# A change to a kernel

A Trainium2 kernel in Tile. Each change is traced through the code before it is run; then its result is given, and at the end why.

## The inputs

From the reference program:

~~~python
D_MODEL = 1024
BATCH = 1
SEQ = 256
DEPTH = 1
GRID_W = 64
CTX_LEN = 256
RMS_EPS = 1e-6
D_MIX = 2 * D_MODEL
HEAD_DIM = 64
SSD_WIDTH = D_MIX // 2
SSD_HEADS = SSD_WIDTH // HEAD_DIM
SSD_GROUPS = 4
SSD_HPG = SSD_HEADS // SSD_GROUPS
SSD_STATE = 128
SSD_CONV = 5
SSD_CHUNK = 128
SSD_CONV_DIM = SSD_WIDTH + 2 * SSD_GROUPS * SSD_STATE
HY_WIDTH = D_MIX - SSD_WIDTH
HY_HEADS = HY_WIDTH // HEAD_DIM
HY_ORDER = 2
HY_SHORT = 3
HY_EMB = 33
HY_BANDS = (HY_EMB - 1) // 2
HY_HIDDEN = 64
HY_TARGET = 1e-2
HY_FAST_DECAY = 0.3
HY_SLOW_DECAY = 1.5
HY_MAX_DECAY = math.log(HY_TARGET) / HY_FAST_DECAY
HY_MIN_DECAY = math.log(HY_TARGET) / HY_SLOW_DECAY
PEER_HEADS = 8
PEER_KEYS = 128
PEER_EXPERTS = PEER_KEYS * PEER_KEYS
PEER_TOPK = 16
PEER_DKEY = 256
PEER_BLOCK = 128
OFF_XBC = SSD_WIDTH
OFF_DT = OFF_XBC + SSD_CONV_DIM
OFF_HY = OFF_DT + 2 * SSD_HEADS
D_IN_PROJ = OFF_HY + (HY_ORDER + 1) * HY_WIDTH
DEPTH_2 = 2
CHUNK = 64
D_MIX_2 = D_MODEL
A_HEADS = 6
A_HEAD_DIM = 64
def setup_inputs(seed=0):
    out = dict(first_inputs(seed))
    for name, value in second_inputs(seed + 1).items():
        if name != "x":
            out[name + "_2"] = value
    return out
def setup_inputs(seed=0):
    import zlib
    import numpy as np
    out = dict(_drawn_inputs(seed))
    spreads = {}
    factors = {'ssd_d': 3.331,
     'ssd_norm': 3.019,
     'a_w_up_2': 7.981,
     'a_ln_b_2': 3.832,
     'a_v_down_2': 4.089,
     'a_v_up_2': 4.314,
     'c_ln_g_2': 3.414,
     'c_ln_b_2': 12.549}
    for name, (base, spread) in spreads.items():
        noise = np.random.default_rng([zlib.crc32(name.encode()), seed]).standard_normal(out[name].shape)
        drawn = base * np.exp(spread * noise) if base else spread * noise
        out[name] = jnp.asarray(drawn.astype(out[name].dtype))
    for name, factor in factors.items():
        out[name] = (out[name] * factor).astype(out[name].dtype)
    return out
~~~

## The kernel

This version passes the check below. Parts that the changes do not touch are left out, as marked.

~~~python
from contextlib import ExitStack
import math
import numpy as np
import concourse.bass as bass
import concourse.tile as tile
from concourse import mybir
F32 = mybir.dt.float32
F32R = mybir.dt.float32r
U32 = mybir.dt.uint32
I32 = mybir.dt.int32
AF = mybir.ActivationFunctionType
ALU = mybir.AluOpType
AX = mybir.AxisListType
PSUM = bass.MemoryType.PSUM
P = 128
T = 256
D = 1024
# ... lines 18 to 20 left out
def _pad(a):
    a = np.asarray(a, np.float32)
    out = np.zeros((P, a.shape[1]), np.float32)
    out[: a.shape[0]] = a
    return out
class Pack:
    def __init__(self):
        self.parts, self.at, self.n = [], {}, 0
    def add(self, name, a):
        a = np.asarray(a, np.float32)
        self.at[name] = (self.n, a.shape[1])
        self.n += a.shape[1]
        self.parts.append(a)
    def array(self):
        return np.ascontiguousarray(np.concatenate(self.parts, axis=1))
# ... lines 36 to 38 left out
def constants():
# ... lines 40 to 42 left out
    tri = [np.eye(P), s <= t, s < t, s >= t, s > t, np.ones((P, P)),
           np.broadcast_to(s % 32 == 0, (P, P)), (s // 64) == (t // 64)]
    out["k_tri"] = np.concatenate([np.asarray(a, np.float32) for a in tri], axis=1)
    L = T
    m, f = np.arange(P)[:, None], np.arange(P)[None, :] + 0.5
    ang = [2 * np.pi * f * (2 * m + par) / (2 * L) for par in range(2)]
# ... lines 49 to 62 left out
TRI = {"id": 0, "le": 1, "lt": 2, "ge": 3, "gt": 4, "one": 5, "sel": 6, "b64": 7}
def pack_first(x):
    pk = Pack()
# ... lines 66 to 75 left out
    pk.add("dt_bias", _pad(x["ssd_dt_bias"][0].reshape(32, 1)))
    pk.add("w1", _pad(x["hy_w1"][0]))
    pk.add("w2", _pad(x["hy_w2"][0]))
    pk.add("b1", _pad(x["hy_b1"][0][:, None]))
    pk.add("b2", _pad(x["hy_b2"][0][:, None]))
    pk.add("freq", _pad(x["hy_sin_freq"][0].T))
    rw = Pack()
    row = lambda v: np.asarray(v, np.float32).reshape(1, -1)
    rw.add("a_log", row(x["ssd_a_log"][0]))
    rw.add("filt_bias", row(x["hy_filt_bias"][0]))
    rw.add("g1b", row(x["b_mod"][0][2048:3072]))
    rw.add("g2b", row(x["b_mod"][0][5120:6144]))
    rw.add("final_norm", row(x["final_norm"]))
    return pk, rw
def host_first(x):
# ... lines 91 to 93 left out
    out["w_mod"] = np.ascontiguousarray(
        x["w_mod"][0].reshape(4, 2, P, 12, 512).transpose(3, 0, 2, 1, 4)).reshape(12, 4, P, 1024)
    w = x["w_in"][0]
    out["w_in"] = _blocks(np.concatenate([w[:, :3072], w[:, 3104:]], axis=1)).reshape(48, P, 1024)
    out["w_dt"] = np.ascontiguousarray(w[:, 3072:3104].reshape(8, P, 32).transpose(1, 0, 2)).reshape(P, 256)
# ... lines 99 to 101 left out
def weave(*gens):
    due = [0.0] * len(gens)
    left = set(range(len(gens)))
    while left:
        for i, (g, rate) in enumerate(gens):
# ... lines 107 to 111 left out
def chain(*gens):
    for g in gens:
        yield from g
def blend(main, side, n_main, n_side):
    done = 0
    for i, _ in enumerate(main):
# ... lines 118 to 120 left out
    for _ in side:
# ... lines 122 to 130 left out
class K:
    def __init__(self, ctx, tc, ins, pk_at, rw_at, dbg=None):
        self.ctx, self.tc, self.nc, self.ins = ctx, tc, tc.nc, ins
        self.pk_at, self.rw_at = pk_at, rw_at
        self.dbg = dbg
        self.more, self.turn_f, self.turn_h = None, 0, 0
        pool = lambda **k: ctx.enter_context(tc.tile_pool(**k))
        self.const = pool(name="const", bufs=1)
# ... lines 139 to 141 left out
        nc = self.nc
        npk = ins["pk"].shape[1]
        self.pk_t = self.const.tile([P, npk], F32, name="pk_t")
        nc.sync.dma_start(self.pk_t, ins["pk"])
        self.tri_t = self.const.tile([P, 8 * P], F32, name="tri")
        nc.sync.dma_start(self.tri_t, ins["k_tri"])
        self.rows = self.const.tile([P, D], F32, name="rows")
# ... lines 149 to 155 stand in the diff
        return self.tri_t[:, i * P:(i + 1) * P]
    def pk(self, name, i=0, n=1, parts=P):
        o = self.pk_at[name][0] + i
        return self.pk_t[:parts, o:o + n]
    def row(self, name, i=0, n=None, parts=P):
        o, w = self.rw_at[name]
        n = w if n is None else n
        return self.ins["rw"][0:1, o + i:o + i + n].to_broadcast([parts, n])
    def next_gain(self):
        n = next(self.gains, None)
        if n is not None:
            self.nc.sync.dma_start(self.rows, self.row(n))
    def show(self, name, ap):
        if self.dbg is not None and name in self.dbg:
            self.nc.sync.dma_start(self.dbg[name], ap)
    def split(self, src, wh, wl):
        nc = self.nc
        nc.scalar.copy(wh, src)
        nc.vector.tensor_tensor(wl, src, wh.bitcast(F32), ALU.subtract)
# ... lines 175 to 207 left out
    def rows_product(self, po, blocks, first, last):
        for tb in range(2):
            ts_ = slice(tb * P, (tb + 1) * P)
            for i, (ah, al, wh, wl) in enumerate(blocks):
                for nh in range(2):
                    ns = slice(nh * 512, (nh + 1) * 512)
                    self.mm3(po[tb * 2 + nh], ah[:, ts_], al[:, ts_], wh[:, ns], wl[:, ns], first and i == 0, last and i == len(blocks) - 1)
    def rstd_small(self, out, ss, n, eps_imm=1e-6):
        nc = self.nc
        k = ss.shape[1]
        nc.vector.tensor_scalar(out, ss, 1.0 / n, eps_imm, ALU.mult, ALU.add)
        nc.gpsimd.tensor_tensor(out, out, self.mhalf[:, :k], ALU.pow)
    def rstd(self, pst, groups, n, heads=1, eps=1e-6, floor=None):
        nc = self.nc
        c, ng = groups[0][0].shape[0], len(groups)
        ones = self.tri("one")[:c, 0:1] if heads == 1 else self.tri("b64")[:, 0:P:64]
        m = ng * 2 * heads
        pss = pst([P, 4], "pss")
        for g, terms in enumerate(groups):
            for t in range(2):
                o = (g * 2 + t) * heads
                for i, v in enumerate(terms):
                    nc.tensor.matmul(pss[:, o:o + heads], v[:, t * P:(t + 1) * P], ones, start=i == 0, stop=i == len(terms) - 1)
        r = self.small.tile([P, 4], F32, name="r4", tag="r4", bufs=2)
        if floor is None:
            nc.vector.tensor_scalar(r[:, :m], pss[:, :m], 1.0 / n, eps, ALU.mult, ALU.add)
        else:
            nc.vector.tensor_scalar(r[:, :m], pss[:, :m], floor, None, ALU.max)
        nc.gpsimd.tensor_tensor(r[:, :m], r[:, :m], self.mhalf[:, :m], ALU.pow)
        out = pst([P, ng, T], "prs")
        w = c // heads
        for g in range(ng):
            for t in range(2):
                for h in range(heads):
                    o = (g * 2 + t) * heads + h
                    nc.tensor.matmul(out[h * w:(h + 1) * w, g, t * P:(t + 1) * P], r[:, o:o + 1].to_broadcast([P, w]), self.tri("id"),
                                     start=True, stop=True)
        return out[:c]
    def sin(self, out, a, tmp):
        nc = self.nc
        M = 12582912.0
        nc.vector.tensor_scalar(tmp, a, 1.0 / (2 * math.pi), M, ALU.mult, ALU.add)
        nc.vector.tensor_scalar(tmp, tmp, M, None, ALU.subtract)
        C1 = 6.28125
        C2 = float(np.float32(2 * math.pi - C1))
        C3 = 2 * math.pi - C1 - C2
        nc.vector.scalar_tensor_tensor(a, tmp, -C1, a, ALU.mult, ALU.add)
        nc.vector.scalar_tensor_tensor(a, tmp, -C2, a, ALU.mult, ALU.add)
        nc.vector.scalar_tensor_tensor(a, tmp, -C3, a, ALU.mult, ALU.add)
        nc.vector.tensor_scalar(a, a, 3.1415925, -3.1415925, ALU.min, ALU.max)
        nc.scalar.activation(out, a, AF.Sin)
def rms_rows(k, pool, x):
    nc = k.nc
    xn = pool.tile([P, D], F32, name="xn", tag="xn", bufs=2)
    ss = k.small.tile([P, 1], F32, name="ss", tag="ss", bufs=4)
    nc.scalar.activation(xn, x, AF.Square, accum_out=ss)
# ... lines 264 to 270 left out
        pt = pst([P, 4, P], "pt")
        for j in range(4):
            nc.tensor.transpose(pt[:, j, :], src[:, (b0 + j) * P:(b0 + j + 1) * P], k.tri("id"))
# ... lines 274 to 291 left out
class Phase1:
    def __init__(self, k, x_t):
        self.k, self.x_t = k, x_t
        nc, ins = k.nc, k.ins
# ... lines 296 to 329 left out
    def pst(self, shape, name, tag="m"):
        return self.ps.tile(shape, F32, name=name, tag=tag, bufs=2)
# ... lines 332 to 338 left out
    def mod_chunk(self, nb):
        k, nc = self.k, self.k.nc
        pm = self.pst([P, 512], "pm", "pj")
# ... lines 342 to 419 left out
    def decays(self):
        k, nc, pst = self.k, self.k.nc, self.pst
# ... lines 422 to 436 left out
            nc.tensor.transpose(pd4[:, b, :], dtT[:, b * P:(b + 1) * P], k.tri("id")[:32, :32])
# ... lines 438 to 449 left out
        pr = pst([16, 2, T], "pr")
# ... lines 451 to 467 left out
        for i, (c, dr, _) in enumerate(self.combos[:6]):
            nc.vector.tensor_tensor(wst[:, i, :], wst[:, i, :], dt[:, c, dr * 16:dr * 16 + 16], ALU.mult)
    def t4(self, shape, name):
        return self.s.tile(shape, F32, name=name, tag="t4", bufs=3)
    def t2(self, shape, name):
        return self.s.tile(shape, F32, name=name, tag="t2", bufs=6)
    def t1(self, shape, name):
        return self.s.tile(shape, F32, name=name, tag="t1", bufs=4)
    def ahead(self, shape, name, size):
        return self.s.tile(shape, F32, name=name, tag="p%d" % size, bufs=2)
# ... lines 478 to 495 left out
    def ssd_group(self, g):
        k, nc, pst, dt, wst = self.k, self.k.nc, self.pst, self.dt, self.wst
        BT, xsT, CT, sz = self.pre
        bt = self.t2([P, 4, P], "bt")
        pt = pst([P, 4, P], "pbt")
        for b in range(4):
            nc.tensor.transpose(pt[:, b, :], BT.rearrange("p j t -> p (j t)")[:, b * P:(b + 1) * P], k.tri("id"))
# ... lines 503 to 508 left out
                    nc.tensor.transpose(pt[:, j, i, :], xsT[:, i].rearrange("p j t -> p (j t)")[:, (b + j) * P:(b + j + 1) * P], k.tri("id"))
# ... lines 510 to 513 left out
        bc = lambda ap: ap[:, :, None].to_broadcast([P, 4, 64])
# ... lines 515 to 538 left out
        for c in range(2):
            cs = slice(c * P, (c + 1) * P)
# ... lines 541 to 545 left out
        for i in range(2):
            Ms, Cs = [], []
            for dr in range(2):
                pR = pst([P, 2, 2, P], "pR", "x")
                h0 = 4 * g + 2 * i
                for j in range(2):
                    nc.tensor.matmul(pR[:, j], k.tri("id")[:16, h0 + j:h0 + j + 1].to_broadcast([16, P]), self.csr[:, dr, :], start=True, stop=True)
# ... lines 553 to 564 left out
            py = pst([P, 2, P], "py", "acc")
# ... lines 566 to 577 left out
            sq = self.t1([P, T], "sq")
# ... lines 579 to 585 left out
    def filters(self, w):
        k, nc, ins, pst = self.k, self.k.nc, self.k.ins, self.pst
# ... lines 588 to 593 left out
        for i, (wn, bn, kk) in enumerate((("w1", "b1", 33), ("w2", "b2", 64))):
# ... lines 595 to 597 left out
            nc.vector.tensor_scalar(a, ph, k.pk(bn, 0, 1, 64), k.pk("freq", i, 1, 64), ALU.add, ALU.mult)
            tmp = w.tile([64, T], F32, name="hb")
# ... lines 600 to 603 left out
        for nh in range(2):
            dec = w.tile([P, 2, 512], F32, name="dec")
            nc.sync.dma_start(dec, ins["k_decay"].rearrange("p (b n) -> p b n", b=2)[:, :, nh * 512:nh * 512 + 512])
            for q in range(2):
                cs = slice(nh * 512, (nh + 1) * 512)
# ... lines 609 to 645 left out
    def hyena_group(self, g):
        k, nc, pst, dft = self.k, self.k.nc, self.pst, self.dft
        uT = self.pre
        cs = slice(g * 256, g * 256 + 256)
        z = uT[0]
        for q in range(2):
# ... lines 652 to 655 left out
                    nc.tensor.transpose(pt[:, tb, i], z[:, i, tb::2], k.tri("id"))
# ... lines 657 to 680 left out
            py = pst([P, 2, 2, P], "pyh")
# ... lines 682 to 696 left out
            sq = self.t2([P, 2, T], "hsq")
# ... lines 698 to 735 left out
    def tile(self, shape, dtype, name, n=2):
        size = 1
        for x in shape[1:]:
            size *= x
        i = self.turn.get(name, 0)
        self.turn[name] = (i + 1) % n
        if (name, i) not in self.have:
            assert self.o + size <= self.v.shape[1]
            self.have[name, i] = self.o
            self.o += size
        o = self.have[name, i]
        v = self.v[:, o:o + size]
        if dtype != F32:
            v = v.bitcast(dtype)
        dims = " ".join("abcde"[:len(shape) - 1])
        return v.rearrange("p (%s) -> p %s" % (dims, dims), **dict(zip("abcde", shape[1:]))) if len(shape) > 2 else v
class Phase2:
    def __init__(self, k, x_t, s2, b2, g2):
        self.k, self.x_t = k, x_t
        nc, ins, tc = k.nc, k.ins, k.tc
# ... lines 756 to 778 left out
    def pst(self, shape, name, tag="m"):
        return self.ps.tile(shape, F32, name=name, tag=tag, bufs={"pj": 2, "m": 2, "acc": 4}[tag])
    def norm(self, x_t, s2, b2):
        k, nc = self.k, self.k.nc
        for b in range(2):
            ss = k.small.tile([P, 1], F32, name="ss", tag="ss", bufs=4)
# ... lines 785 to 802 left out
    def select(self):
# ... lines 804 to 809 left out
        for h in range(8):
            for s in range(2):
                pq = self.pst([P, 512], "pq", "pj")[:, :T]
# ... lines 813 to 884 left out
                nc.tensor.transpose(pt[:, j], v.rearrange("p h k -> p (h k)"), k.tri("id"))
# ... lines 886 to 901 left out
    def gates(self):
        k, nc, t = self.k, self.k.nc, self.t
        places = Carve(self.A, 112, P)
        for t0 in range(0, T, 4):
# ... lines 906 to 920 left out
            nc.scalar.copy(part[:, :, t0 % 16:t0 % 16 + 4].rearrange("p e t -> p t e"), pg)
# ... lines 922 to 947 left out
    def finish(self, g2):
        k, nc, x_t = self.k, self.k.nc, self.x_t
        for tb in range(2):
# ... lines 951 to 953 left out
            for nh in range(2):
                ns = slice(nh * 512, (nh + 1) * 512)
# ... lines 956 to 959 left out
            ss = k.small.tile([P, 1], F32, name="ss", tag="ss", bufs=4)
            nc.scalar.activation(x1, y, AF.Square, accum_out=ss)
            r = k.small.tile([P, 1], F32, name="rs", tag="rs", bufs=4)
            k.rstd_small(r, ss, D)
            fn = k.stream.tile([P, D], F32, name="fn", tag="wf", bufs=4)
            nc.sync.dma_start(fn, k.row("final_norm"))
            nc.vector.scalar_tensor_tensor(x_t[:, tb], y, r, fn, ALU.mult, ALU.mult)
SQ = math.exp(-0.5)
NH = 6
def constants_second():
    i = np.arange(P)
    out = {}
    lev = []
    for j in range(7):
        n = 1 << j
# ... lines 975 to 989 stand in the diff
    out["k_attn"] = np.concatenate(m, axis=1).astype(np.float32)
    j = np.arange(P)
    rows = [j, j % 32] + [np.where(j // 32 % 2 == h, j % 32, -4096) for h in range(2)]
    out["k_rows"] = np.ascontiguousarray(np.broadcast_to(np.concatenate(rows).astype(np.float32), (P, 4 * P)))
    return out
def pack_second(x, l, pk, rw):
    g = lambda n: x[n + "_2"][l]
    add = lambda n, a: pk.add("%s.%d" % (n, l), a)
    for n in ("shift_mu", "a_a0", "a_k_k", "a_k_a", "a_ln_g", "a_ln_b", "b_q_norm_g",
# ... lines 999 to 1010 stand in the diff
def host_second(x):
    out = {"positions": x["positions_2"], "a_v_up": x["a_v_up_2"][0]}
    kr = lambda w: np.concatenate([np.zeros((D, 64), np.float32), w[:, 1664:1696], np.zeros((D, 32), np.float32)], axis=1)
    for l in range(2):
        w = x["w_in_2"][l]
        out["w_in2.%d" % l] = _blocks(np.concatenate([w[:, :1664], kr(w), w[:, 1696:]], axis=1)).reshape(18, P, 1024)
        out["w_out2.%d" % l] = x["w_out_2"][l]
        out["a_up.%d" % l] = np.concatenate([x[n + "_2"][l] for n in ("a_w_up", "a_a_up", "a_g_up")], axis=0)
        out["w_uq.%d" % l] = np.ascontiguousarray(x["b_w_uq_2"][l].reshape(2, P, 576).transpose(1, 0, 2)).reshape(P, 1152)
        out["w_ukv.%d" % l] = np.ascontiguousarray(x["b_w_ukv_2"][l].reshape(P, 6, 2, 64).transpose(0, 2, 1, 3)).reshape(P, 768)
        out["w_s.%d" % l] = np.ascontiguousarray(x["c_w_s_2"][l].transpose(2, 0, 1)).reshape(P, 512)
    for n in ("gate", "up"):
        out["d_" + n] = _blocks(x["dense_w_%s_2" % n][0]).reshape(22, P, 1024)
        out["m_" + n] = np.ascontiguousarray(
# ... lines 1025 to 1027 left out
    out["router"] = np.ascontiguousarray(x["moe_router_2"][0].reshape(8, P, 8).transpose(1, 0, 2)).reshape(P, 64)
    return out
class Phase3:
    def __init__(self, k, x_t, l, shared):
        self.k, self.x_t, self.l, self.sh = k, x_t, l, shared
        nc, ins, tc = k.nc, k.ins, k.tc
# ... lines 1034 to 1043 left out
    def pst(self, shape, name, tag="m"):
        return self.ps.tile(shape, F32, name=name, tag="a" if tag == "m" else tag, bufs=2)
    def pk(self, name, i=0, n=1, parts=P):
        return self.k.pk("%s.%d" % (name, self.l), i, n, parts)
    def t(self, shape, name, tag=None):
        return self.m.tile(shape, F32, name=name, tag=tag or name, bufs=1)
    def norm(self, rows_out=None):
        k, nc, gain = self.k, self.k.nc, self.k.rows
        for b in range(2):
            ss = k.small.tile([P, 1], F32, name="ss", tag="ss", bufs=4)
            xn = k.stream.tile([P, D], F32, name="xn", tag="wf", bufs=4)
            nc.scalar.activation(xn, self.x_t[:, b], AF.Square, accum_out=ss)
            r = k.small.tile([P, 1], F32, name="rs", tag="rs", bufs=4)
            k.rstd_small(r, ss, D)
            for half in (slice(0, 512), slice(512, 1024)):
                nc.vector.scalar_tensor_tensor(xn[:, half], self.x_t[:, b, half], r, gain[:, half], ALU.mult, ALU.mult)
            def evac(b0, pt, b=b):
                at = slice(b0, b0 + 4), slice(b * P, (b + 1) * P)
# ... lines 1062 to 1078 left out
    def sums(self, tag, terms, ones, name="pn"):
        nc = self.k.nc
        pn = self.pst([P, T], name, tag)
        for i, v in enumerate(terms):
            nc.tensor.matmul(pn, self.k.tri(ones), v, start=i == 0, stop=i == len(terms) - 1)
        return pn
    def rwkv_pre(self):
        k, nc, l, t = self.k, self.k.nc, self.l, self.t
        pst = lambda shape, name: self.pst(shape, name, "a")
# ... lines 1088 to 1094 left out
        nc.sync.dma_start(w0, k.row("a_w0.%d" % l))
# ... lines 1096 to 1104 left out
        for c in range(2):
            pq = pst([P, 384], "pq")
            nc.tensor.matmul(pq, lo[0:32, c * P:(c + 1) * P], self.up[0:32], start=True, stop=True)
            nc.vector.tensor_tensor(qt[:, c], pq, w0, ALU.add)
# ... lines 1109 to 1116 left out
    def rwkv_pair(self, b, slot):
        k, nc, l, sh = self.k, self.k.nc, self.l, self.sh
        t = lambda shape, name: self.m.tile(shape, F32, name=name, tag="%s_%d" % (name, slot))
        pst = lambda shape, name: self.pst(shape, name, "r%d" % slot)
        sums = lambda terms, ones: self.sums("r%d" % slot, terms, ones)
        lev, up, lo = sh["lev"], self.up, self.lo
        cs = slice(b * P, (b + 1) * P)
# ... lines 1124 to 1128 left out
        nc.tensor.matmul(pa, up[32:64, cs], lo[32:64], start=True, stop=True)
        nc.scalar.activation(ba, pa, AF.Sigmoid, bias=self.pk("a_a0", b))
        pg = pst([P, T], "pg")
        nc.tensor.matmul(pg, up[64:128, cs], lo[64:128], start=True, stop=True)
        nc.scalar.copy(g, pg)
        yield
        sq = t([P, T], "sq")
        nrm = t([P, T], "nrm")
        nc.vector.tensor_scalar(kap, kk, self.pk("a_k_k", b), None, ALU.mult)
        nc.scalar.activation(sq, kap, AF.Square)
        pr = k.rstd(pst, [[sq]], 1.0, heads=2, floor=1e-24)
        nc.vector.tensor_tensor(kap, kap, pr[:, 0], ALU.mult)
# ... lines 1141 to 1146 left out
        if l == 0:
            self.shifted(6 + b, v)
            nc.sync.dma_start(sh["v_first"][:, b], v)
        else:
            pu = pst([P, T], "pu")
            nc.tensor.matmul(pu, self.vu[:, cs], self.vd, start=True, stop=True)
            nc.scalar.activation(nrm, pu, AF.Sigmoid, bias=self.pk("a_v0", b))
            va = self.v_all[:, b]
            nc.sync.dma_start(v, sh["v_first"][:, b])
            nc.vector.tensor_tensor(v, v, va, ALU.subtract)
# ... lines 1157 to 1161 left out
        for c in range(2):
            nc.tensor.matmul(qc[:, c].rearrange("p i t -> p (i t)"), self.qt[:, c, cs], le_lt, start=True, stop=True)
# ... lines 1164 to 1167 left out
        KR = t([P, 2, 2, P], "KR")
        BK = t([P, 2, 2, P], "BK")
        E3 = t([P, 2, P], "sq")
        for c in range(2):
            nc.scalar.activation(KR[:, c], qc[:, c], AF.Exp, bias=hm[:, c:c + 1], scale=-SQ)
            nc.scalar.activation(E3[:, c], qc[:, c, 0], AF.Exp, bias=nhm[:, c:c + 1], scale=SQ)
        nc.vector.tensor_tensor(BK[:, :, 0], E3, c2(ba), ALU.mult)
        nc.vector.tensor_tensor(KR[:, :, 1], KR[:, :, 1], c2(kap), ALU.mult)
        nc.vector.tensor_tensor(KR[:, :, 0], KR[:, :, 0], c2(r), ALU.mult)
        nc.vector.tensor_tensor(BK[:, :, 1], E3, c2(kk), ALU.mult)
        yield
# ... lines 1179 to 1204 stand in the diff
            B, Y = t([P, 4, P], "B"), t([P, 4, P], "Y")
            nc.gpsimd.tensor_tensor(B, AT, lev[:, n + 1][:, None].to_broadcast([P, 4, P]), ALU.mult)
            pY = pst([P, 4, P], "pY")
            for i in range(4):
                nc.tensor.matmul(pY[:, i], B[:, i], X[:, i], start=True, stop=True)
            nc.scalar.copy(Y, pY)
            yield
            pXT = pst([P, 4, P], "pXT")
            for i in range(4):
                nc.tensor.matmul(pXT[:, i], Y[:, i], XT[:, i], start=True, stop=True)
            if n < 6:
                pX = pst([P, 4, P], "pX")
                for i in range(4):
# ... lines 1218 to 1225 stand in the diff
                    nc.tensor.transpose(pt[:, i], s, k.tri("id"))
                nc.scalar.copy(tok, pt)
            yield
# ... lines 1229 to 1241 stand in the diff
                nc.tensor.matmul(pU[:, j], XT[:, 2 * j + c], R[:, j], start=True, stop=True)
            nc.vector.tensor_scalar(U[:, c], pU, -1.0, None, ALU.mult)
# ... lines 1244 to 1262 stand in the diff
        sq = t([P, T], "sq")
        nc.scalar.activation(sq, yT, AF.Square)
        yield
        rs = k.rstd(pst, [[sq]], 64.0, heads=2, eps=64e-5)
        nc.vector.scalar_tensor_tensor(yT, yT, self.pk("a_ln_g", b), rs[:, 0], ALU.mult, ALU.mult)
        yield
        nc.vector.scalar_tensor_tensor(kk, r, self.pk("a_r_k", b), kk, ALU.mult, ALU.mult)
        pb = sums([kk], "b64")
        nc.vector.tensor_tensor(v, pb, v, ALU.mult)
        nc.vector.scalar_tensor_tensor(yT, yT, self.pk("a_ln_b", b), v, ALU.add, ALU.add)
        nc.vector.tensor_tensor(self.oT[:, b], yT, g, ALU.mult)
        self.done.add("pair%d" % b)
        yield
    def mla(self):
        k, nc, l, t = self.k, self.k.nc, self.l, self.t
        pst = lambda shape, name: self.pst(shape, name, "a")
        sums = lambda terms, ones: self.sums("a", terms, ones)
        win = k.ins["w_in2.%d" % l]
        self.wq = t([P, 2, 576], "w_uq")
        nc.sync.dma_start(self.wq, k.ins["w_uq.%d" % l].rearrange("p (b n) -> p b n", b=2))
        self.wkv = t([P, 768], "w_ukv")
        nc.sync.dma_start(self.wkv, k.ins["w_ukv.%d" % l])
        self.cq = cq = t([P, 2, T], "cq")
        sq = t([P, 2, T], "msq")
        for b in range(2):
            nc.scalar.copy(cq[:, b], self.product(win[10 + b]))
            yield
        self.ck = ck = t([P, T], "ck")
        nc.scalar.copy(ck, self.product(win[12]))
        yield
        nc.scalar.activation(sq, cq, AF.Square)
        r = k.rstd(pst, [[sq[:, 0], sq[:, 1]]], 256.0)[:, 0]
        for b in range(2):
            nc.vector.scalar_tensor_tensor(cq[:, b], cq[:, b], self.pk("b_q_norm_g", b), r, ALU.mult, ALU.mult)
        yield
        self.kr = kr = t([P, T], "kr")
        nc.scalar.copy(kr[64:96], self.product(win[13])[64:96])
        yield
        nc.scalar.activation(sq[:, 0], ck, AF.Square)
        r = k.rstd(pst, [[sq[:, 0]]], 128.0)[:, 0]
        nc.vector.scalar_tensor_tensor(ck, ck, self.pk("b_kv_norm_g", 0), r, ALU.mult, ALU.mult)
        yield
        self.vt = vt = t([P, 2, 384], "vt")
        for c in range(2):
            pv = pst([P, 384], "pvt")
# ... lines 1308 to 1313 stand in the diff
                for g in list(heads):
                    try:
                        next(g)
                    except StopIteration:
                        heads.remove(g)
                yield
        oT = self.oT[:, 3:6]
        sq = t([P, 3, T], "w_ukv")
        nc.scalar.activation(sq, oT, AF.Square)
        r = k.rstd(pst, [[sq[:, b] for b in range(3)]], 384.0)[:, 0]
# ... lines 1324 to 1358 stand in the diff
        sc = 1.0 / math.sqrt(96.0)
        psc = pst([P, 2, T], "psc")
        for qb in range(2):
            n = (qb + 1) * P
            nc.tensor.matmul(psc[:, qb, :n], qk[:, 0, qb * P:(qb + 1) * P], qk[:, 1, :n], start=True, stop=True)
        for qb in range(2):
            n = (qb + 1) * P
            nc.vector.tensor_tensor(p[:, qb, :n], psc[:, qb, :n], sh["attn"][:, qb, :n], ALU.add)
            nc.vector.tensor_reduce(mx[:, qb:qb + 1], p[:, qb, :n], AX.X, ALU.max)
# ... lines 1368 to 1376 left out
        pt = pst([P, 2, 2, P], "ptp")
        for qb in range(2):
            for kb in range(qb + 1):
                nc.tensor.transpose(pt[:, qb, kb], p[:, qb, kb * P:(kb + 1) * P], k.tri("id"))
        nc.scalar.copy(pT[:, 0, 0], pt[:, 0, 0])
        nc.scalar.copy(pT[:, 1], pt[:, 1])
        yield
        po = pst([P, 2, P], "po")
        hp = slice(64 * (h % 2), 64 * (h % 2) + 64)
        for qb in range(2):
            for kb in range(qb + 1):
                nc.tensor.matmul(po[hp, qb], vt[:, kb, h * 64:(h + 1) * 64], pT[:, qb, kb], start=kb == 0, stop=kb == qb)
        nc.scalar.copy(self.oT[hp, 3 + h // 2], po[hp].rearrange("p q t -> p (q t)"))
        yield
    def gmlp(self):
        k, nc, l, t = self.k, self.k.nc, self.l, self.t
        pst = lambda shape, name: self.pst(shape, name, "a")
        sums = lambda terms, ones: self.sums("a", terms, ones)
        win = k.ins["w_in2.%d" % l]
        ws = t([P, 4, P], "w_s", "pT_h1")
        nc.sync.dma_start(ws, k.ins["w_s.%d" % l].rearrange("p (g t) -> p g t", g=4))
        nc.vector.tensor_tensor(ws, ws, k.tri("le")[:, None].to_broadcast([P, 4, P]), ALU.mult)
# ... lines 1399 to 1405 stand in the diff
        for i in range(2):
            nc.scalar.activation(u[:, i], self.product(win[14 + i]), AF.Gelu)
            yield
        pm = sums([v[:, 0], v[:, 1]], "one")
        for i in range(2):
            nc.vector.scalar_tensor_tensor(v[:, i], pm, -1.0 / 256, v[:, i], ALU.mult, ALU.add)
        sq = t([P, 2, T], "gsq", "pT_h0")
        nc.scalar.activation(sq, v, AF.Square)
        yield
        r = k.rstd(pst, [[sq[:, 0], sq[:, 1]]], 256.0)[:, 0]
# ... lines 1416 to 1419 left out
        vt = t([P, 2, T], "gsq", "pT_h0")
        pt = pst([P, 2, 2, P], "pgv")
        for n in range(2):
            for i in range(2):
                nc.tensor.transpose(pt[:, n, i], v[:, i, n * P:(n + 1) * P], k.tri("id"))
        nc.scalar.copy(vt, pt.rearrange("p n i c -> p n (i c)"))
        yield
        o = self.oT[:, 6:8]
        for i in range(2):
            py = pst([P, 2, P], "pgy")
            for n in range(2):
                for j in range(2):
                    g = 2 * i + j
                    nc.tensor.matmul(py[64 * j:64 * j + 64, n], vt[:, n, g * 64:(g + 1) * 64], ws[:, g], start=True, stop=True)
            ov = o[:, i].rearrange("p (n t) -> p n t", n=2)
            nc.vector.tensor_tensor(ov, py, bs[:, i, None, :].to_broadcast([P, 2, P]), ALU.add)
            nc.vector.tensor_tensor(o[:, i], o[:, i], u[:, i], ALU.mult)
        yield
        sq = t([P, 2, T], "gsq", "pT_h0")
        nc.scalar.activation(sq, o, AF.Square)
        r = k.rstd(pst, [[sq[:, 0], sq[:, 1]]], 256.0)[:, 0]
# ... lines 1441 to 1444 left out
    def out_proj(self):
# ... lines 1446 to 1461 left out
        for tb in range(2):
            for nh in range(2):
                ns = slice(nh * 512, (nh + 1) * 512)
                nc.vector.tensor_tensor(x_t[:, tb, ns], x_t[:, tb, ns], po[tb * 2 + nh], ALU.add)
def shared_second(k, pool):
    nc, ins = k.nc, k.ins
    sh = {}
# ... lines 1469 to 1497 stand in the diff
class Dense(Phase3):
    def __init__(self, k, x_t, l):
        self.k, self.x_t, self.l = k, x_t, l
        nc, tc, ins = k.nc, k.tc, k.ins
        with tc.tile_pool(name="p4w", bufs=1) as self.w, tc.tile_pool(name="p4ps", bufs=1, space=PSUM) as self.ps:
            self.hh = self.w.tile([P, 8, T], F32R, name="hh")
# ... lines 1504 to 1522 left out
            for tb in range(2):
                for nh in range(2):
                    ns = slice(nh * 512, (nh + 1) * 512)
                    nc.vector.tensor_tensor(x_t[:, tb, ns], x_t[:, tb, ns], po[tb * 2 + nh], ALU.add)
            k.more = None
    def pst(self, shape, name, tag="m"):
        return self.ps.tile(shape, F32, name=name, tag=tag, bufs=2)
class Moe(Phase3):
    ROWS = (128, 160, 128, 128, 128, 32, 32, 32)
    def __init__(self, k, x_t, l, out):
        self.k, self.x_t, self.l = k, x_t, l
        nc, tc, ins = k.nc, k.tc, k.ins
        with tc.tile_pool(name="p5w", bufs=1) as self.w, tc.tile_pool(name="p5ps", bufs=1, space=PSUM) as self.ps:
# ... lines 1536 to 1540 left out
            with tc.tile_pool(name="p5s", bufs=1) as more:
# ... lines 1542 to 1547 left out
                with tc.tile_pool(name="p5e", bufs=1) as self.e:
# ... lines 1549 to 1552 left out
                    with tc.If(over > 0):
# ... lines 1554 to 1557 left out
                        for b in range(2):
                            self.store(b, slice(0, D))
                k.more = None
    def pst(self, shape, name, tag="m"):
        return self.ps.tile(shape, F32, name=name, tag=tag, bufs={"gu": 2, "dn": 2, "sg": 2, "m": 1, "x": 1}[tag])
    def route(self, r):
# ... lines 1564 to 1570 left out
        for b in range(2):
            pl = self.pst([P, NE], "pl")
            ts_ = slice(b * P, (b + 1) * P)
            for d in range(8):
                k.mm3(pl, self.hh[:, d, ts_], self.hl[:, d, ts_], rH[:, d], rL[:, d], d == 0, d == 7)
# ... lines 1576 to 1599 left out
        nc.tensor.matmul(pp[:, 1], k.tri("one"), sel[:, 0], start=True, stop=False)
        nc.tensor.matmul(pp[:, 1], k.tri("lt"), sel[:, 1], start=False, stop=True)
        for b in range(2):
            nc.tensor.matmul(pp[:, 2], k.tri("one"), sel[:, b], start=b == 0, stop=b == 1)
# ... lines 1604 to 1616 left out
        pr = r.tile([P, 7, NE, NE], F32, name="kpr")
# ... lines 1618 to 1638 left out
    def one_hot(self, dst, kind, s, b, n=P):
# ... lines 1640 to 1686 left out
        pt = self.pst([P, T], "pt")
        for b in range(2):
            nc.tensor.transpose(pt[:, b * P:(b + 1) * P], hot[:, b].bitcast(F32), k.tri("id"))
# ... lines 1690 to 1705 left out
        pt = self.pst([P, 2, T], "pt32")
        for b in range(2):
            for h in range(2):
                nc.tensor.transpose(pt[:, h, b * P:(b + 1) * P], hot[:, b, h], k.tri("id"))
# ... lines 1710 to 1763 left out
        for _ in rest:
# ... lines 1765 to 1777 left out
        for _ in self.big(self.unit(s, hot[:, :, 0], xh, xl)):
            pass
        self.pos = keep
    def big(self, x, more=None):
# ... lines 1782 to 1822 left out
        pt = self.pst([P, 4, P], "pta")
# ... lines 1824 to 1875 left out
    def small(self, s):
# ... lines 1877 to 1881 left out
        for h in range(2):
            cs = range(4 * h, min(4 * h + 4, 7))
# ... lines 1884 to 1900 left out
                nc.tensor.transpose(pt[:, i, :n], a[:n, i * P:(i + 1) * P], k.tri("id")[:n, :n])
# ... lines 1902 to 1928 left out
def host_arrays(x):
    pk, rw = pack_first(x)
# ... lines 1931 to 1940 left out
    ins = {n: nc.dram_tensor("in_%s_dram" % n.replace(".", "_"), a.shape, mybir.dt.from_np(a.dtype), kind="ExternalInput").ap()
           for n, a in arrays.items()}
# ... lines 1943 to 1947 left out
~~~

## The check

Each version is built for the chip and then run in the instruction-level simulator with its race detector on. The run must end, and the outputs must be finite and agree with the reference within bounds. A version can fail by a data race, a semaphore race, a deadlock, NaN or inf, wrong values, a read of memory that it has not written, or a refusal by the build. The simulator fills memory that was never written with NaN and refuses most reads of bytes that still belong to an earlier tile. Tile gives a tile its slot at its first write; tiles of one tag take their slots in the order in which the code first writes them, while other ready work may be reordered; a deadlock over slots is found when the kernel is built.

## Change 1, to the kernel above

~~~diff
--- before.py
+++ after.py
@@ -149,7 +149,7 @@
         self.gains = iter(("mix_norm_g.0", "ffn_norm_g.0", "mix_norm_g.1", "ffn_norm_g.1"))
         self.eps = self.const.tile([P, 1], F32, name="eps")
         nc.vector.memset(self.eps, 1e-6)
-        self.mhalf = self.const.tile([P, 4], F32, name="mhalf")
+        self.mhalf = self.const.tile([P, 12], F32, name="mhalf")
         nc.vector.memset(self.mhalf, -0.5)
     def tri(self, name):
         i = TRI[name]
@@ -975,15 +975,8 @@
         m = (i[:, None] // (2 * n) == i[None, :] // (2 * n)) & (i[None, :] // n % 2 == 1) & (i[:, None] // n % 2 == 0)
         lev.append(m.astype(np.float32))
     out["k_lev"] = np.concatenate([lev[0].T] + lev, axis=1)
-    rot = np.zeros((P, 32), np.float32)
-    for j in range(16):
-        rot[64 + 16 + j, j] = -1.0
-        rot[64 + j, 16 + j] = 1.0
-    inv = np.zeros((P, 1), np.float32)
     f = (10000.0 ** (-np.arange(0, 32, 2, dtype=np.float64) / 32)).astype(np.float32)
-    inv[64:80, 0] = f
-    inv[80:96, 0] = f
-    out["k_rope"] = np.concatenate([rot, inv], axis=1)
+    out["k_rope"] = np.ascontiguousarray(np.broadcast_to(f, (P, 16)))
     q = np.arange(P)[:, None]
     kk = np.arange(T)[None, :]
     m = [np.where(kk // 64 <= (b * P + q) // 64, 0.0, -1e30) for b in range(2)]
@@ -999,12 +992,11 @@
               "b_kv_norm_g", "b_out_g", "c_ln_g", "c_ln_b", "c_out_g"):
         add(n, _cols(g(n)))
     add("a_r_k", _cols(g("a_r_k").reshape(-1)))
-    add("b_q_head_g", _pad(g("b_q_head_g")[:, None]))
-    add("b_k_head_g", _pad(g("b_k_head_g")[:, None]))
     if l == 1:
         add("a_v0", _cols(x["a_v0_2"][0]))
         add("a_v_down", x["a_v_down_2"][0].reshape(3, P, 16).transpose(1, 0, 2).reshape(P, 48))
     rw.add("a_w0.%d" % l, g("a_w0")[None, :])
+    rw.add("b_head_g.%d" % l, np.concatenate([g("b_q_head_g"), g("b_k_head_g")])[None, :])
     rw.add("c_b_s.%d" % l, g("c_b_s").reshape(1, -1))
     for n in ("mix_norm_g", "ffn_norm_g"):
         rw.add("%s.%d" % (n, l), g(n)[None, :])
@@ -1179,26 +1171,28 @@
         QA, QB = t([P, 2, 2, 2, P], "QA"), t([P, 2, 2, 2, P], "QB")
         X, XT = t([P, 4, P], "X"), t([P, 4, P], "XT")
         mask = le_lt.rearrange("p (i t) -> p i t", i=2)[:, None].to_broadcast([P, 2, 2, P])
-        ident = k.tri("id")[:, None].to_broadcast([P, 2, P])
-        def inner(j, i, dst):
-            hp = slice(64 * j, 64 * j + 64)
-            pm = pst([P, 2, 2, P], "pm")
+        heads = [(j, slice(64 * j, 64 * j + 64)) for j in range(2)]
+        def inner(i, dst):
+            pm = [pst([P, 2, 2, P], "pm%d" % j) for j in range(2)]
             for c in range(2):
-                nc.tensor.matmul(pm[:, c].rearrange("p i t -> p (i t)"), BK[hp, c, i], KR[hp, c].rearrange("p i t -> p (i t)"),
-                                 start=True, stop=True)
-            nc.vector.tensor_tensor(dst[:, j], pm, mask, ALU.mult)
+                for j, hp in heads:
+                    nc.tensor.matmul(pm[j][:, c].rearrange("p i t -> p (i t)"), BK[hp, c, i], KR[hp, c].rearrange("p i t -> p (i t)"),
+                                     start=True, stop=True)
+            for j, _ in heads:
+                nc.vector.tensor_tensor(dst[:, j], pm[j], mask, ALU.mult)
+        inner(0, QA)
+        yield
+        pA = [pst([P, 2, P], "pA%d" % j) for j in range(2)]
+        for c in range(2):
+            for j, hp in heads:
+                nc.tensor.matmul(pA[j][:, c], KR[hp, c, 1], BK[hp, c, 0], start=True, stop=True)
+        id4 = k.tri("id")[:, None].to_broadcast([P, 4, P])
         for j in range(2):
-            hp = slice(64 * j, 64 * j + 64)
-            inner(j, 0, QA)
-            pA = pst([P, 2, P], "pA")
-            for c in range(2):
-                nc.tensor.matmul(pA[:, c], KR[hp, c, 1], BK[hp, c, 0], start=True, stop=True)
-            js = slice(2 * j, 2 * j + 2)
-            nc.vector.tensor_tensor(X[:, js], pA, lev[:, 0][:, None].to_broadcast([P, 2, P]), ALU.mult)
-            nc.vector.tensor_tensor(X[:, js], ident, X[:, js], ALU.subtract)
-            nc.vector.tensor_tensor(XT[:, js], QA[:, j, :, 1], lev[:, 1][:, None].to_broadcast([P, 2, P]), ALU.mult)
-            nc.vector.tensor_tensor(XT[:, js], ident, XT[:, js], ALU.subtract)
-            yield
+            nc.vector.tensor_tensor(X[:, 2 * j:2 * j + 2], pA[j], lev[:, 0][:, None].to_broadcast([P, 2, P]), ALU.mult)
+        nc.vector.tensor_tensor(X, id4, X, ALU.subtract)
+        nc.vector.tensor_tensor(XT, QA[:, :, :, 1].rearrange("p j c t -> p (j c) t"), lev[:, 1][:, None].to_broadcast([P, 4, P]), ALU.mult)
+        nc.vector.tensor_tensor(XT, id4, XT, ALU.subtract)
+        yield
         AT = QA[:, :, :, 1].rearrange("p j c t -> p (j c) t")
         tok = t([P, 4, P], "tok")
         for n in range(1, 7):
@@ -1218,8 +1212,8 @@
                     nc.tensor.matmul(pX[:, i], XT[:, i], Y[:, i], start=True, stop=True)
                 nc.vector.tensor_tensor(X, X, pX, ALU.subtract)
             nc.vector.tensor_tensor(XT, XT, pXT, ALU.subtract)
-            if n in (2, 3):
-                inner(n - 2, 1, QB)
+            if n == 3:
+                inner(1, QB)
             if n == 4:
                 pt = pst([P, 4, P], "ptok")
                 for i, s in enumerate((v[:, 0:P], v[:, P:T], BK[:, 0, 0], BK[:, 0, 1])):
@@ -1229,13 +1223,13 @@
         yT, U, S = t([P, T], "yT"), t([P, 2, 2, 64], "U"), t([P, 64], "S")
         R = t([P, 2, 64], "R")
         for c in range(2):
-            for j in range(2):
-                hp = slice(64 * j, 64 * j + 64)
-                pR = pst([P, 64], "pR")
-                nc.tensor.matmul(pR, QB[:, j, c, 1], tok[:, c, hp], start=True, stop=c == 0)
+            pR = [pst([P, 64], "pR%d" % j) for j in range(2)]
+            for j, hp in heads:
+                nc.tensor.matmul(pR[j], QB[:, j, c, 1], tok[:, c, hp], start=True, stop=c == 0)
+            for j, hp in heads:
                 if c:
-                    nc.tensor.matmul(pR, KR[hp, c, 1], S[hp], start=False, stop=True)
-                nc.scalar.copy(R[:, j], pR)
+                    nc.tensor.matmul(pR[j], KR[hp, c, 1], S[hp], start=False, stop=True)
+                nc.scalar.copy(R[:, j], pR[j])
             yield
             pU = pst([P, 2, 64], "pU")
             for j in range(2):
@@ -1244,19 +1238,20 @@
             yield
             if c == 0:
                 pS = pst([P, 64], "pS")
-                for j in range(2):
-                    hp = slice(64 * j, 64 * j + 64)
-                    nc.tensor.matmul(pS[hp], tok[:, 2, hp], U[:, 0, j], start=True, stop=False)
-                    nc.tensor.matmul(pS[hp], tok[:, 3, hp], tok[:, 0, hp], start=False, stop=True)
+                for j, hp in heads:
+                    nc.tensor.matmul(pS[hp], tok[:, 3, hp], tok[:, 0, hp], start=True, stop=False)
+                for j, hp in heads:
+                    nc.tensor.matmul(pS[hp], tok[:, 2, hp], U[:, 0, j], start=False, stop=True)
                 nc.vector.tensor_scalar(S, pS, em[:, 0:1], em[:, 1:2], ALU.mult, ALU.mult)
-            for j in range(2):
-                hp = slice(64 * j, 64 * j + 64)
-                py = pst([P, P], "py")
-                nc.tensor.matmul(py[hp], U[:, c, j], QA[:, j, c, 0], start=True, stop=False)
-                nc.tensor.matmul(py[hp], tok[:, c, hp], QB[:, j, c, 0], start=False, stop=c == 0)
-                if c:
+            py = pst([P, P], "py")
+            for j, hp in heads:
+                nc.tensor.matmul(py[hp], tok[:, c, hp], QB[:, j, c, 0], start=True, stop=False)
+            for j, hp in heads:
+                nc.tensor.matmul(py[hp], U[:, c, j], QA[:, j, c, 0], start=False, stop=c == 0)
+            if c:
+                for j, hp in heads:
                     nc.tensor.matmul(py[hp], S[hp], KR[hp, c, 0], start=False, stop=True)
-                nc.scalar.copy(yT[hp, c * P:(c + 1) * P], py[hp])
+            nc.scalar.copy(yT[:, c * P:(c + 1) * P], py)
             yield
         pm = sums([yT], "b64")
         nc.vector.scalar_tensor_tensor(yT, pm, -1.0 / 64, yT, ALU.mult, ALU.add)
@@ -1308,6 +1303,7 @@
             nc.tensor.matmul(pv, ck[:, c * P:(c + 1) * P], self.wkv[:, 384:], start=True, stop=True)
             nc.scalar.copy(vt[:, c], pv)
         yield
+        yield from self.mla_rows()
         for b in range(3):
             heads = [self.mla_head(2 * b + j, j) for j in range(2)]
             while heads:
@@ -1324,35 +1320,56 @@
         for b in range(3):
             nc.vector.scalar_tensor_tensor(oT[:, b], oT[:, b], self.pk("b_out_g", b), r, ALU.mult, ALU.mult)
         yield
+    def mla_rows(self):
+        k, nc, sh, t = self.k, self.k.nc, self.sh, self.t
+        pst = lambda shape, name: self.pst(shape, name, "a")
+        gn = t([P, 2, 96], "gn")
+        nc.sync.dma_start(gn, k.row("b_head_g.%d" % self.l).rearrange("p (i n) -> p i n", i=2))
+        self.qkr = t([P, 2, 2, 6, 96], "qkr")
+        sq, ss, r, tmp = t([P, 6, 96], "qksq"), t([P, 2, 6], "qkss"), t([P, 2, 6], "qkrs"), t([P, 2, 6, 32], "qkt")
+        for b in range(2):
+            ts_ = slice(b * P, (b + 1) * P)
+            x = self.qkr[:, b]
+            for h in range(2):
+                pq = pst([P, 288], "pqr")
+                for i in range(2):
+                    nc.tensor.matmul(pq, self.cq[:, i, ts_], self.wq[:, i, h * 288:(h + 1) * 288], start=i == 0, stop=i == 1)
+                nc.scalar.copy(x[:, 0, 3 * h:3 * h + 3], pq.rearrange("p (h n) -> p h n", h=3))
+            yield
+            pk_ = pst([P, 384], "pkr")
+            nc.tensor.matmul(pk_, self.ck[:, ts_], self.wkv[:, :384], start=True, stop=True)
+            nc.vector.tensor_copy(x[:, 1, :, :64], pk_.rearrange("p (h n) -> p h n", h=6))
+            pr = pst([P, 32], "pro")
+            nc.tensor.transpose(pr, self.kr[64:96, ts_], k.tri("id")[64:96, 64:96])
+            nc.scalar.copy(x[:, 1, :, 64:], pr[:, None, :].to_broadcast([P, 6, 32]))
+            yield
+            for i in range(2):
+                nc.scalar.activation(sq, x[:, i], AF.Square)
+                nc.vector.tensor_reduce(ss[:, i], sq, AX.X, ALU.add)
+            k.rstd_small(r.rearrange("p i h -> p (i h)"), ss.rearrange("p i h -> p (i h)"), 96.0)
+            yield
+            nc.vector.tensor_tensor(x, x, r[:, :, :, None].to_broadcast([P, 2, 6, 96]), ALU.mult)
+            nc.vector.tensor_tensor(x, x, gn[:, :, None, :].to_broadcast([P, 2, 6, 96]), ALU.mult)
+            yield
+            flat = lambda ap: ap.rearrange("p i h n -> p (i h) n")
+            rope, tf = flat(x)[:, :, 64:], flat(tmp)
+            tab = lambda v, a, n: v[:, b].rearrange("p s n -> p (s n)")[:, None, a:a + n].to_broadcast([P, 12, n])
+            for i in range(2):
+                nc.vector.tensor_tensor(tf[:, :, 16 * i:16 * i + 16], rope[:, :, 16 - 16 * i:32 - 16 * i], tab(sh["sin"], 16 * i, 16), ALU.mult)
+            nc.vector.tensor_tensor(rope, rope, tab(sh["cos"], 0, 32), ALU.mult)
+            nc.vector.tensor_tensor(rope, rope, tf, ALU.add)
+            yield
     def mla_head(self, h, j):
         k, nc, sh = self.k, self.k.nc, self.sh
         t = lambda shape, name: self.m.tile(shape, F32, name=name, tag="%s_h%d" % (name, j))
         pst = lambda shape, name: self.pst(shape, name, "a")
-        wq, wkv, cq, ck, kr, vt = self.wq, self.wkv, self.cq, self.ck, self.kr, self.vt
-        flat = lambda ap: ap.rearrange("p i t -> p (i t)")
+        vt = self.vt
         qk = t([96, 2, T], "qk")
-        pq = pst([96, T], "pqh")
+        pt = pst([96, 2, T], "pqk")
         for i in range(2):
-            nc.tensor.matmul(pq, wq[:, i, h * 96:(h + 1) * 96], cq[:, i], start=i == 0, stop=i == 1)
-        nc.scalar.copy(qk[:, 0], pq)
-        pk_ = pst([64, T], "pkh")
-        nc.tensor.matmul(pk_, wkv[:, h * 64:(h + 1) * 64], ck, start=True, stop=True)
-        nc.scalar.copy(qk[:64, 1], pk_)
-        nc.vector.tensor_copy(qk[64:96, 1], kr[64:96])
-        yield
-        sq = t([P, 2, T], "qsq")[:96]
-        nc.scalar.activation(sq, qk, AF.Square)
-        pr = k.rstd(pst, [[sq[:, 0]], [sq[:, 1]]], 96.0)
-        for i, gn in enumerate(("b_q_head_g", "b_k_head_g")):
-            nc.vector.scalar_tensor_tensor(qk[:, i], qk[:, i], self.pk(gn, 0, 1, 96), pr[:, i], ALU.mult, ALU.mult)
-        yield
-        pr = pst([P, 2, T], "prot")
-        ro = slice(64, 96)
-        nc.tensor.matmul(flat(pr[ro]), sh["rot"][ro], flat(qk[ro]), start=True, stop=True)
-        bc = lambda v: v[ro, None, :].to_broadcast([32, 2, T])
-        nc.vector.tensor_tensor(qk[ro], qk[ro], bc(sh["cos"]), ALU.mult)
-        nc.vector.tensor_tensor(sq[ro], pr[ro], bc(sh["sin"]), ALU.mult)
-        nc.vector.tensor_tensor(qk[ro], qk[ro], sq[ro], ALU.add)
+            for b in range(2):
+                nc.tensor.transpose(pt[:, i, b * P:(b + 1) * P], self.qkr[:, b, i, h], k.tri("id"))
+        (nc.scalar.copy if j else nc.vector.tensor_copy)(qk, pt)
         yield
         p, pT = t([P, 2, T], "prob"), t([P, 2, 2, P], "pT")
         mx, sm = t([P, 2], "mx"), t([P, 2], "sm")
@@ -1399,7 +1416,7 @@
         bs = t([P, 2, P], "b_s")
         for g in range(4):
             nc.sync.dma_start(bs[64 * (g % 2):64 * (g % 2) + 64, g // 2], k.row("c_b_s.%d" % l, g * P, P, parts=64))
-        u, v = t([P, 2, T], "gu", "qsq_h0"), t([P, 2, T], "gv", "prob_h0")
+        u, v = t([P, 2, T], "gu", "qk_h0"), t([P, 2, T], "gv", "prob_h0")
         for i in range(2):
             nc.scalar.activation(v[:, i], self.product(win[16 + i]), AF.Gelu)
             yield
@@ -1469,29 +1486,28 @@
     lev = pool.tile([P, 8, P], F32, name="lev")
     nc.sync.dma_start(lev, ins["k_lev"].rearrange("p (n t) -> p n t", n=8))
     sh["lev"] = lev
-    rp = pool.tile([P, 33], F32, name="rp")
-    nc.sync.dma_start(rp, ins["k_rope"])
-    sh["rot"] = rp[:, :32]
     at = pool.tile([P, 2, T], F32, name="attn")
     nc.sync.dma_start(at, ins["k_attn"].rearrange("p (b n) -> p b n", b=2))
     sh["attn"] = at
     sh["v_first"] = k.dram.tile([P, 3, T], F32, name="v_first")
-    ro = slice(64, 96)
-    sn = pool.tile([P, T], F32, name="sin")
-    cs = pool.tile([P, T], F32, name="cos")
+    sn = pool.tile([P, 2, 2, 16], F32, name="sin")
+    cs = pool.tile([P, 2, 2, 16], F32, name="cos")
     with k.tc.tile_pool(name="rope", bufs=1) as tp:
-        pi = tp.tile([P, T], I32, name="pos_i")
-        nc.sync.dma_start(pi[ro], ins["positions"][0:1, :].to_broadcast([32, T]))
-        ang = tp.tile([P, T], F32, name="ang")
-        nc.vector.tensor_copy(ang[ro], pi[ro])
-        nc.vector.tensor_scalar(ang[ro], ang[ro], rp[ro, 32:33], None, ALU.mult)
-        tmp = tp.tile([P, T], F32, name="ang_k")
-        k.sin(sn[ro], ang[ro], tmp[ro])
-        nc.vector.tensor_scalar(ang[ro], ang[ro], math.pi / 2, None, ALU.add)
-        nc.vector.tensor_scalar(tmp[ro], ang[ro], math.pi, -2 * math.pi, ALU.is_gt, ALU.mult)
-        nc.vector.tensor_tensor(ang[ro], ang[ro], tmp[ro], ALU.add)
-        nc.vector.tensor_scalar(ang[ro], ang[ro], 3.1415925, -3.1415925, ALU.min, ALU.max)
-        nc.scalar.activation(cs[ro], ang[ro], AF.Sin)
+        t = lambda name, dtype=F32, shape=(P, 2, 16): tp.tile(list(shape), dtype, name=name)
+        fr, pi, pf = t("freq", shape=(P, 16)), t("pos_i", I32, (P, 2)), t("pos_f", shape=(P, 2))
+        nc.sync.dma_start(fr, ins["k_rope"])
+        nc.sync.dma_start(pi, ins["positions"].rearrange("o (b p) -> p (o b)", p=P))
+        nc.vector.tensor_copy(pf, pi)
+        ang, tmp = t("ang"), t("ang_k")
+        nc.vector.tensor_tensor(ang, fr[:, None, :].to_broadcast([P, 2, 16]), pf[:, :, None].to_broadcast([P, 2, 16]), ALU.mult)
+        k.sin(sn[:, :, 1], ang, tmp)
+        nc.vector.tensor_scalar(sn[:, :, 0], sn[:, :, 1], -1.0, None, ALU.mult)
+        nc.vector.tensor_scalar(ang, ang, math.pi / 2, None, ALU.add)
+        nc.vector.tensor_scalar(tmp, ang, math.pi, -2 * math.pi, ALU.is_gt, ALU.mult)
+        nc.vector.tensor_tensor(ang, ang, tmp, ALU.add)
+        nc.vector.tensor_scalar(ang, ang, 3.1415925, -3.1415925, ALU.min, ALU.max)
+        for i in range(2):
+            nc.scalar.activation(cs[:, :, i], ang, AF.Sin)
     sh["sin"], sh["cos"] = sn, cs
     return sh
 NE = 8
~~~

### Trace

1. Hunks in order.
- `mhalf` widens to [P,12].
- `k_rope` becomes [P,16] of frequencies; `rot` and `inv` go.
- The head gains move from `pk` to the row `b_head_g` (192 values).
- `inner` handles both heads with two live PSUM tiles under tag `r<slot>` (bufs=2); `pA` likewise; X and XT are finished whole.
- `inner(1, QB)` runs once, at n == 3.
- `pR` becomes two live tiles; the `pS` and `py` groups are interleaved across heads; one `py` per c.
- `mla_rows` is new: SBUF tags gn, qkr, qksq, qkss, qkrs, qkt; PSUM tag "a".
- `mla_head` transposes `qkr` into `pqk`; `qsq`, `rstd`, `prot` go.
- `gmlp`'s `u` moves to tag `qk_h0`.
- `sin` and `cos` become [P,2,2,16]; positions load token-major.

2. `mhalf`: the memset covers 12 columns and `mla_rows` calls `rstd_small` with k = 12, so `mhalf[:, :12]` is in range. The GpSimd pow has `r` and `mhalf` in SBUF, which is legal.

3. Slots under `r<slot>`, two of them. Do two live tiles plus a third deadlock? pm0 and pm1 take both, their mask multiplies release them, then pA0 and pA1 take both. At n == 3 the multiplies follow the `X` and `XT` subtracts in program order, and those release pX and pXT. pR0 and pR1 are released by `nc.scalar.copy(R[:, j], pR[j])` before pU. At c = 0, pS and py are live together: two slots. At c = 1, pR needs S from pS, already evacuated. No cycle forms. Each pm is 512 fp32, one bank.

4. Row tiles. The Trainium skill (PSUM — Partial Sum Buffer) says two TensorE writes from different row tiles of one tiling mode into one bank and quadrant collide.

5. `py` is now one tile. At c = 1, `py[hp], S[hp], KR[hp, c, 0]` runs with row 0 into partitions 0-63 and then row 64 into partitions 64-127, back to back in one bank. Is that a collision? Head 0 writes quadrants 0-1 and head 1 quadrants 2-3, so no quadrant is shared, and the skill's rule goes by bank and quadrant. The same page also quotes the vendor's wider sentence that different row tiles cannot share a bank at once. The old code gave each head its own `py`, so that separation is removed. The measured error is per bank and quadrant, which these writes avoid; a per-bank check would flag them. This stays open.

6. Written-bits. `pS[0:64]` starts, clearing quadrants 0-1; `pS[64:128]` starts, clearing quadrants 2-3 only; both then accumulate. `py` behaves the same way. The sums only change order. Both heads write all 128 columns before the whole-tile copy into yT. In pm[j], c = 1 clears bits of c = 0 but not its data, and nothing accumulates afterwards.

7. X and XT. X[:, 0:2] and X[:, 2:4] are written before `id4 - X`. XT reads QA as (j c), matching `js = 2j..2j+2` of the old code; `inner(0, QA)` has written both heads. QB is fully written at n == 3, before pR reads it.

8. `mla_rows` values, b = 0 and 1. wq columns 0-287 hold heads 0-2 and 288-575 heads 3-5, 96 each, which matches `h * 96`; pq is 1152 bytes. `wkv[:, :384]` gives six heads of 64, 1536 bytes. `kr[64:96]` is written by `nc.scalar.copy(kr[64:96], ...)`, and the transpose pairs it with `id[64:96, 64:96]`, starting on the same partition, giving [128,32]. The step-0 PSUM read fills `x[:, 1, :, 64:]`. Every byte of x is written before Square. `tensor_reduce` along X takes [P,6,96] to [P,6]. The mean over 96 plus 1e-6 equals the old `rstd`. The broadcast operands have at most three free dimensions, all starting at partition 0.

9. `sq` at i = 0, 1 is one tile rewritten; Tile orders the second Square after the first reduce. `wkv` shares tag `w_ukv` with the final `sq`, which is written after its last reader, now `pkr`.

10. Rope signs. The old `rot[80+j, j] = -1` gives out[j] = -x[16+j], and `rot[64+j, 16+j] = 1` gives out[16+j] = x[j]. New, i = 0: `tf[0:16] = rope[16:32] * sin[0:16]`, where `sn[:, :, 0]` is -sin. i = 1: `tf[16:32] = rope[0:16] * sin[16:32]`, with +sin. Both read rope before the cos multiply overwrites it. `tmp` [P,2,6,32] flattens to [P,12,32]. The signs agree.

11. Tables. `"o (b p) -> p (o b)"` puts token b·128+p at pi[p, b], matching `ts_`. A DRAM row is a run of one element with step 128. The Trainium skill (DMA: Bandwidth & Descriptors) says a strided last dimension lowers to one descriptor per element: 256 here, far below 65,535. That passage states a cost and not a refusal, and does not settle how the builder treats it. The dtype is I32 on both sides, so the sync queue casts nothing, given the old I32 load of the same tensor. `k.sin` leaves the reduced angle in `ang` for the cos path; both cos halves are written.

12. `mla_head`. `qkr[:, b, i, h]` is [128,96]; its transpose is [96,128] into `pt`, 512 fp32, one bank, all four blocks written. One engine copies each `pt`, and two live tiles sit in different banks. The lines between softmax and `pT` are left out.

13. `u` on `qk_h0`: u is [P,2,T], 2048 bytes, equal per partition to qk. With one slot, u's first write waits for the last `qk` release, or the reverse. `v` already takes `prob_h0` and is written before u, so any interleaving with the heads would already be bound by that tag. The lines that order `gmlp` against `mla` are left out.

14. SBUF per partition. New: qkr 2·2·6·96·4 = 9216, qksq 2304, qkt 1536, gn 768, qkss and qkrs 96: 13,920 bytes. Freed: qsq_h0 and qsq_h1 4096, sin and cos 2048 − 512 = 1536, rp 132: 5,764. Net growth is about 8 KiB. The pool total cannot be formed from the printed lines. Moving `u` off `qsq_h0` keeps that tag from surviving.

15. Weighing. No printed line forces a wrong value, an unwritten read or a slot cycle. Three risks remain: 8 KiB more SBUF, the element-wise position DMA, and the two row tiles in the single `py` bank. The last is the riskiest new access; `hp = slice(64 * j, 64 * j + 64)` puts the writes on disjoint quadrants, which meets the measured rule. A pass is the likelier forecast, with a refusal by the build or a bank conflict next.

Verdict before the run: it passes the check (chance of passing: 55 in 100).

### Result

The version passed the check. It also gave the right result on a Trainium2 chip.

## Why change 1 passed

A near version failed with a data race:

~~~text
PsumBankConflict: PSUM bank conflict (core 0): PE WRITE(pA_15433) and the earlier PE WRITE(pA_15433) both use PSUM bank 5, partitions 0-31, and nothing orders them: the earlier instruction is PE instruction #7621 and engine PE is only synchronized with PE instructions through #7609. PSUM collision: two Tensor Engine matmuls from different row tiles (stationary operands at SBUF partitions 0 and 64, tiling mode 64x128) write the same PSUM bank quadrant (partitions 0-127 and 0-127) without ordering. The PE array runs different row tiles of one tiling mode concurrently; on trn2 this is NRT error 1004 (PSUM_COLLISION) at 4 or more fp32 columns per matmul and silently wrong sums at 1-2 columns.
[cut]
~~~

From that version to this one:

~~~diff
--- before.py
+++ after.py
@@ -1183,10 +1183,11 @@
         inner(0, QA)
         yield
-        pA = pst([P, 4, P], "pA")
+        pA = [pst([P, 2, P], "pA%d" % j) for j in range(2)]
         for c in range(2):
             for j, hp in heads:
-                nc.tensor.matmul(pA[:, 2 * j + c], KR[hp, c, 1], BK[hp, c, 0], start=True, stop=True)
+                nc.tensor.matmul(pA[j][:, c], KR[hp, c, 1], BK[hp, c, 0], start=True, stop=True)
         id4 = k.tri("id")[:, None].to_broadcast([P, 4, P])
-        nc.vector.tensor_tensor(X, pA, lev[:, 0][:, None].to_broadcast([P, 4, P]), ALU.mult)
+        for j in range(2):
+            nc.vector.tensor_tensor(X[:, 2 * j:2 * j + 2], pA[j], lev[:, 0][:, None].to_broadcast([P, 2, P]), ALU.mult)
         nc.vector.tensor_tensor(X, id4, X, ALU.subtract)
         nc.vector.tensor_tensor(XT, QA[:, :, :, 1].rearrange("p j c t -> p (j c) t"), lev[:, 1][:, None].to_broadcast([P, 4, P]), ALU.mult)
@@ -1223,10 +1224,11 @@
         R = t([P, 2, 64], "R")
         for c in range(2):
-            pR = pst([P, 2, 64], "pR")
+            pR = [pst([P, 64], "pR%d" % j) for j in range(2)]
             for j, hp in heads:
-                nc.tensor.matmul(pR[:, j], QB[:, j, c, 1], tok[:, c, hp], start=True, stop=c == 0)
+                nc.tensor.matmul(pR[j], QB[:, j, c, 1], tok[:, c, hp], start=True, stop=c == 0)
+            for j, hp in heads:
                 if c:
-                    nc.tensor.matmul(pR[:, j], KR[hp, c, 1], S[hp], start=False, stop=True)
-            nc.scalar.copy(R, pR)
+                    nc.tensor.matmul(pR[j], KR[hp, c, 1], S[hp], start=False, stop=True)
+                nc.scalar.copy(R[:, j], pR[j])
             yield
             pU = pst([P, 2, 64], "pU")
~~~

The change interleaves the two heads' matmuls, and those that read `KR[hp, c, 1]` or `BK[hp, c, i]` take their stationary operand from partitions 0-63 or 64-127: two row tiles. The deciding rule stands both in the message and in the Trainium skill (PSUM — Partial Sum Buffer): writes from different row tiles of one tiling mode into one bank and quadrant collide unless something orders them, and the message adds that the array runs such tiles concurrently.

In the near version `pA = pst([P, 4, P], "pA")` is 512 fp32, one bank. `pA[:, 2 * j + c]` gives the heads different columns but the same partitions, "0-127 and 0-127", and the later write to pA_15433 in bank 5 is not ordered after the earlier one, #7621. The line `pA = [pst([P, 2, P], "pA%d" % j) for j in range(2)]` gives each head a live tile and so a bank of its own. The near `pR` also puts both row tiles into one bank on partitions 0-127 at c = 1, with a 128-row matmul between the two; the message does not name it, and no run shows whether it conflicts.

The passing version still has one bank under two row tiles: `py[hp], S[hp], KR[hp, c, 0]`. There `hp` puts the outputs on partitions 0-63 and 64-127, disjoint quadrants. The skill page also quotes a wider per-bank sentence; the message goes by quadrant, and the chip run was right.

The trace in hindsight. Step 4 decided it: pm, pA and pR have "each head in its own tile and bank", which the near version lacked for pA and pR. Step 5's open doubt on `py` is settled: the check goes by bank and quadrant, so the single `py` passes, and the chip gave the right result. The build also accepted the strided position DMA of step 11 and the growth of step 14 (13,920 − 5,764 = 8,156 bytes). Step 13 rested on left-out lines for the order of `gmlp` and `mla`, and step 14 on an unprinted pool total. Step 4's "different tiling modes" agrees with the message, which speaks of row tiles "of one tiling mode".

To carry over. When matmuls whose stationary operands start at different partitions (0 and 64) are brought next to each other or into one PSUM tile, check whether their outputs share a bank and a 32-partition quadrant. Different columns do not separate them; a separate live tile or disjoint output quadrants did here.
